# A change to a kernel

A Trainium2 kernel in raw Bass. Each change is traced through the code before it is run; then its result is given, and at the end why.

## The inputs

From the reference program:

~~~python
D_MODEL = 1024
BATCH = 1
SEQ = 512
DEPTH = 2
DEC_BATCH = 8
DEC_SEQ = 16
PAST_LEN = 512
CHUNK = 64
Q_BLOCK = 128
N_A_LAYERS = max(1, DEPTH // 2)
N_B_LAYERS = DEPTH - N_A_LAYERS
HD_A = 64
H_A = D_MODEL // (2 * HD_A)
QA = H_A * 2 * HD_A
HD_B = 64
H_B = D_MODEL // HD_B
QB = H_B * HD_B
ROT_DIM = HD_A // 4
ROPE_THETA = 500000.0
D_FF = 2816
RMS_EPS = 1e-6
FORGET_BIAS_INIT = 2.0
kernel_name = 'yoco_diff_fox_macaron_stream_step'
_drawn_inputs = setup_inputs
def setup_inputs(seed: int = 0) -> dict:
    key = jax.random.key(seed)
    ks = jax.random.split(key, 22)
    D = D_MODEL
    def nrm(k, shape, scale):
        return scale * jax.random.normal(k, shape, dtype=jnp.float32)
    return {
        'x_prompt': nrm(ks[0], (BATCH, SEQ, D), 1.0),
        'x_sample': nrm(ks[1], (DEC_BATCH, DEC_SEQ, D), 1.0),
        'cache_a_k': nrm(ks[2], (N_A_LAYERS, DEC_BATCH, PAST_LEN, H_A, 2, HD_A), 1.0),
        'cache_a_v': nrm(ks[3], (N_A_LAYERS, DEC_BATCH, PAST_LEN, H_A, 2 * HD_A), 1.0),
        'cache_b_k': nrm(ks[4], (DEC_BATCH, PAST_LEN, H_B, HD_B), 1.0),
        'cache_b_v': nrm(ks[5], (DEC_BATCH, PAST_LEN, H_B, HD_B), 1.0),
        'cache_b_logf': jax.nn.log_sigmoid(FORGET_BIAS_INIT + nrm(ks[6], (DEC_BATCH, PAST_LEN, H_B), 1.0)),
        'g_norm': 1.0 + nrm(ks[7], (DEPTH, 3, D), 0.02),
        'w_ffn_gate': nrm(ks[8], (DEPTH, 2, D, D_FF), D ** -0.5),
        'w_ffn_up': nrm(ks[9], (DEPTH, 2, D, D_FF), D ** -0.5),
        'w_ffn_down': nrm(ks[10], (DEPTH, 2, D_FF, D), D_FF ** -0.5),
        'w_qkv_a': nrm(ks[11], (N_A_LAYERS, D, 3 * QA), D ** -0.5),
        'lambda_a': nrm(ks[12], (N_A_LAYERS, 4, HD_A), 0.1),
        'g_sub_a': 1.0 + nrm(ks[13], (N_A_LAYERS, 2 * HD_A), 0.02),
        'w_o_a': nrm(ks[14], (N_A_LAYERS, QA, D), QA ** -0.5),
        'g_kv_b': 1.0 + nrm(ks[15], (D,), 0.02),
        'w_kv_b': nrm(ks[16], (D, 2 * QB), D ** -0.5),
        'w_f_b': nrm(ks[17], (D, H_B), D ** -0.5),
        'b_f_b': FORGET_BIAS_INIT + nrm(ks[18], (H_B,), 0.1),
        'w_q_b': nrm(ks[19], (N_B_LAYERS, D, QB), D ** -0.5),
        'w_o_b': nrm(ks[20], (N_B_LAYERS, QB, D), QB ** -0.5),
        'g_final': 1.0 + nrm(ks[21], (D,), 0.02),
    }
def setup_inputs(seed=0):
    import zlib
    import numpy as np
    out = dict(_drawn_inputs(seed))
    spreads = {}
    factors = {'g_sub_a': 4.038,
     'g_kv_b': 7.941,
     'g_final': 20.743,
     'cache_b_logf': 8.188,
     'b_f_b': 3.409}
    for name, (base, spread) in spreads.items():
        noise = np.random.default_rng([zlib.crc32(name.encode()), seed]).standard_normal(out[name].shape)
        drawn = base * np.exp(spread * noise) if base else spread * noise
        out[name] = __import__('jax').numpy.asarray(drawn.astype(out[name].dtype))
    for name, factor in factors.items():
        out[name] = (out[name] * factor).astype(out[name].dtype)
    return out
~~~

## The kernel

This version passes the check below. Parts that the changes do not touch are left out, as marked.

~~~python
from contextlib import ExitStack, contextmanager
from functools import partial
import concourse.bass as bass
from concourse import mybir
F32 = mybir.dt.float32
F32R = mybir.dt.float32r
BF16 = mybir.dt.bfloat16
ALU = mybir.AluOpType
ACT = mybir.ActivationFunctionType
AX = mybir.AxisListType.X
P = 128
D = 1024
KB = D // P
NP, DB, DS = 512, 8, 16
# ... lines 15 to 20 left out
PAST = 512
PB = PAST // P
PAIR = 8
# ... lines 24 to 52 left out
def products(sets):
    order = []
    for s in sets:
        more = s > sets[0]
# ... lines 57 to 59 left out
class Plan:
# ... lines 61 to 67 left out
        self.tiles("oa", SQ_TILES, 1)
# ... lines 69 to 105 left out
    def ffn(self, f):
        for g, pairs in enumerate(GROUPS):
            sets, turned = sets_of(f, g), self.loads % 2
# ... lines 109 to 129 left out
PLAN = Plan()
UNIT, LOAD = PLAN.unit, PLAN.load
BASE = {name: UNIT[name, 0] for name in ("qkv", "oa", "kv", "wf", "kv_rest", "qb", "ob")}
# ... lines 133 to 138 left out
def x_orders():
    plain = (by_block("5", "764"), by_block("15", "y26734"), by_block("15", "62734")[:-5] + [(x, 3) for x in "26734"])
    blocks = [("x", k) for k in range(KB)]
# ... lines 142 to 156 left out
FINAL = [(0, 0, 0), (1, 0, 1), (0, 1, 2), (1, 1, 3), (0, 2, 6), (1, 2, 4), (0, 3, 7), (1, 3, 0), (0, 4, 1), (1, 4, 2)]
# ... lines 158 to 170 left out
def yoco_stream_step(nc, x_prompt, x_sample, cache_a_k, cache_a_v, cache_b_k, cache_b_v, cache_b_logf,
# ... lines 172 to 175 left out
    with ExitStack() as ctx:
# ... lines 177 to 183 left out
        def sem(name):
            if name not in sems:
                sems[name] = ctx.enter_context(nc.semaphore(name))
            return sems[name]
# ... lines 188 to 195 left out
        R1 = sb("R1", [P, 14144])
# ... lines 197 to 212 left out
        PS = ctx.enter_context(nc.psum_tensor("PS", [P, 8, 512], F32))
# ... lines 214 to 256 left out
            half, i = {"W11": (0, 0), "S3": (0, 1), "W21": (0, 1), "W12": (1, 0), "S4": (1, 0), "W22": (1, 1)}[role]
            return set_at(f, g, s)[half].rearrange("p (k i m) -> p k i m", k=4, i=2)[:, :, i, :]
# ... lines 259 to 265 stand in the diff
        qh = R1[:, 8960:14080].rearrange("p (h t) -> p h t", h=PAIR)
        queries = {"A": R1[:, 8192:8448].rearrange("p (h m) -> p h m", h=PAIR),
                   "B": vreg[:, 4352:4608].rearrange("p (h m) -> p h m", h=PAIR)}
        FS = R1[:, 8192:8832], rB[:, :]
# ... lines 270 to 307 left out
        def wide(bank, n=T):
# ... lines 309 to 320 left out
        def mask(at, n=P, rows=slice(0, P)):
# ... lines 322 to 333 left out
        w_loaded2 = [sem("w2_loaded0"), sem("w2_loaded1")]
        w_hi_made, w_split, w_used = sem("w_hi_made"), sem("w_split"), sem("w_used")
# ... lines 336 to 344 stand in the diff
            sp.dma_start(cst[:, IDENT:IDENT + P], shape_consts[:, IDENT:IDENT + P]).then_inc(sem("ident_in"), 16)
            def tile(unit, slot, view, src):
                sp.wait_ge(w_split, unit - 1)
                sp.dma_start(view, src).then_inc(w_loaded[slot], 16)
            def set_load(f, g, s, parts=(0, 1)):
# ... lines 350 to 352 left out
                for part in parts:
# ... lines 354 to 357 left out
                    rows = w[part * 512:(part + 1) * 512, at:at + 2 * P].rearrange("(k p) m -> p k m", p=P)
                    sp.dma_start(set_at(f, g, s)[part].rearrange("p (k m) -> p k m", k=4), rows).then_inc(landed, 16)
# ... lines 360 to 362 left out
            def load_constants():
                sp.dma_start(cst[:, K_SPREAD:K_COMP0], shape_consts[:, SPREAD:STEP + DS]).then_inc(setup_in, 16)
                sp.dma_start(cst[:, K_COMP0:NKEPT], shape_consts[:, COMP0:NCONST]).then_inc(setup_in, 16)
                for c in range(2):
                    rows = slice(64 * c, 64 * c + 64)
                    sp.dma_start(mask_in[rows, 0:3 * P], shape_consts[0:64, IDENT:IDENT + 3 * P]).then_inc(setup_in, 16)
                    sp.dma_start(mask_in[rows, 3 * P:5 * P], shape_consts[64:P, IDENT:IDENT + 2 * P]).then_inc(setup_in, 16)
                sp.dma_start(mask_in[0:DB, 5 * P:6 * P], new_mask.rearrange("o (b k) -> (o b) k", b=DB)).then_inc(setup_in, 16)
# ... lines 371 to 373 left out
            def load_ffn(f):
                l, j = f // 2, f % 2
                done = 0
                for g, pairs in enumerate(GROUPS):
# ... lines 378 to 382 left out
                    rows = w_ffn_down[l, j][done * 2 * P:(done + pairs) * 2 * P, :]
# ... lines 384 to 390 left out
            def load_square(w, name, free=None, f=None):
                base, s, first = BASE[name], SLOT[name], 0
                if free is not None:
# ... lines 394 to 400 left out
                    sp.wait_ge(w_used, base + 1)
# ... lines 402 to 407 left out
            def load_rows(w, base, par, n_tiles, first=0):
                with sp.Fori(0, n_tiles) as n:
                    for u in range(4):
                        s = (par + u) % 2
# ... lines 412 to 421 stand in the diff
                        for to, of in ((key_block(g, PB), slice(PAST, T)), (slice(P * g, P * g + PAST), slice(0, PAST))):
                            src = f_scr[h:h + 8, of].rearrange("h (o n) -> h o n", o=1)
                            sp.dma_start(forget_at(b, g)[:, to], src.to_broadcast([8, DS, of.stop - of.start])).then_inc(sem("f_in" + x), 16)
                def rows(p):
                    if f_scr is not None:
                        for c in range(2):
# ... lines 428 to 467 stand in the diff
                sp.dma_start(xN[:, 4, at], x_sample[:, :, at].rearrange("b t d -> (b t) d")).then_inc(x_in[c], 16)
# ... lines 469 to 474 left out
            load_square(w_o_a[0], "oa", ((w_used, BASE["oa"] - 1), (sem("pt_readyA"), PAIR * 4 - 1)), 1)
            load_ffn(1)
            load_rows(w_kv_b, BASE["kv"], SLOT["kv"], 1)
            sp.wait_ge(w_used, BASE["kv"])
# ... lines 479 to 487 left out
            sp.wait_ge(w_used, BASE["qb"])
# ... lines 489 to 501 left out
        def _(pool):
            made = [0]
            def split(unit, slot, words, landed, made_by_now=None):
                pool.wait_ge(w_loaded[slot], landed)
                pool.wait_ge(w_used, unit - 1)
# ... lines 507 to 545 left out
        def _(pe):
            def flip(dst, src, rows=P):
                return pe.transpose(dst, src, cst[0:rows, IDENT:IDENT + rows])
            def half_flip(dst, src, r):
                rows = slice(64 * r, 64 * r + 64)
                return pe.transpose(dst, src[rows], cst[rows, IDENT + 64 * r:IDENT + 64 * r + 64])
# ... lines 552 to 640 left out
            def ffn_sets(f, g, free=None, unseeded=(), stat=None, stat_at=None):
                sets = sets_of(f, g)
                for s in sets:
                    i, first, more = PLAN.set[f, g, s], s == sets[0], s > sets[0]
# ... lines 645 to 671 left out
            def ffn_down(f, g, n, hooks=None):
# ... lines 673 to 676 left out
                blocks = [hidden_at(f, b) for b in range(n)]
# ... lines 678 to 748 left out
            def token_tile(name, n, seen, norm, between=None, hooks={}):
                at = BASE[name] + n * ROW_TILES
                for u in range(4):
# ... lines 752 to 770 left out
                    last.then_inc(w_used, 1)
# ... lines 772 to 782 left out
            def tail_flips(x, w, half):
# ... lines 784 to 787 left out
                for j in range(4):
                    h = half * 4 + j
                    last = flip(PS[:, 7, j * P:(j + 1) * P], nat[:, w, TB - 1, h * P:(h + 1) * P])
                last.then_inc(sem("heads_turned"), 1)
            def flips(x, w):
                calls = []
                for half in range(2):
# ... lines 795 to 805 stand in the diff
                    return
                n = h * 4 + blocks[0]
                if n >= 1:
                    pe.wait_ge(sem(("exp_done" if x == "A" else "nb_ready") + x), n)
                for t in blocks:
                    at = score_columns(t)
                    for c in range(2):
                        rows = slice(64 * c, 64 * c + 64)
                        pe.matmul(PS[:, c, at], qh[rows, h, t * P:(t + 1) * P], kT[rows, h, 0:(t + 1) * P], start=True, stop=False)
                    for c in range(2):
                        rows = slice(64 * c, 64 * c + 64)
                        out = PS[:, c, at.stop - P:at.stop]
                        if x == "A":
                            last = pe.matmul(out, mask(M_EYE0, P, rows), mask(M_CHUNKED, P, rows), start=False, stop=True)
                        else:
                            pe.matmul(out, mask(M_EYE0, P, rows), mask(M_CAUSAL0, P, rows), start=False, stop=False)
                            last = pe.matmul(out, mask(M_EYE1, P, rows), mask(M_CAUSAL1, P, rows), start=False, stop=True)
                last.then_inc(sem("s_ready" + x), len(blocks))
# ... lines 824 to 834 stand in the diff
                            pe.wait_ge(sem("os_readB"), b - 1)
# ... lines 836 to 848 stand in the diff
                    pe.wait_ge(sem("p_ready" + x), n + 1)
                    if t == 0 and h > 0:
                        pe.wait_ge(sem("o_read" + x), h)
                        pe.wait_ge(sem("os_read" + x), h)
                    if n >= 1:
                        pe.wait_ge(sem("pt_read" + x), n)
                    for c in parts:
                        for k in range(t + 1):
                            at = (c * (t + 1) + k) * 64
                            for r in range(2):
                                last = half_flip(PS[:, 5 + r, at:at + 64], probs(x, t)[:, c, k * P:(k + 1) * P], r)
                    last.then_inc(sem("pt_ready" + x), 1)
# ... lines 861 to 880 left out
                def output_flips(h):
# ... lines 882 to 886 left out
                    for t in range(PB):
                        last = flip(PS[:, 7, t * P:(t + 1) * P], On[:, t * P:(t + 1) * P])
# ... lines 889 to 895 stand in the diff
                    if b >= 1:
# ... lines 897 to 915 left out
                def stream_turn(b):
                    pe.wait_ge(sem("sexp_done" + x), b * 2 + 2)
                    for g in range(2):
                        for k in range(PB):
                            for r in range(2):
                                at = (4 * g + k) * 64
                                last = half_flip(PS[:, 2 + 2 * r, at:at + 64], (t0, t1)[g][:, key_block(g, k)], r)
                    last.then_inc(sem("pd_ready" + x), 1)
                def stream_turn_new(b):
                    for r in range(2):
                        pe.wait_ge(sem(f"pd_read{x}{r}"), b * 2 + 1)
                    for g in range(2):
                        for r in range(2):
# ... lines 929 to 935 stand in the diff
                        for k in range(PB + 1):
                            for j in range(4):
                                e = slice((4 * g + j) * P, (4 * g + j + 1) * P)
                                v = Vc[:, k, e] if k < PB else vN[:, TB - 1, e]
                                last = pe.matmul(PS[32 * j:32 * j + 32, 2 + 2 * g, 0:P], (t2, sqacc)[g][:, k * P + 32 * j:k * P + 32 * j + 32], v,
                                                 start=(k == 0), stop=(k == PB), tile_position=(0, 32 * j), skip_group_check=True)
                        last.then_inc(sem("pv_ready" + x), 1)
                def stream_sums(b):
                    if b < 0:
                        return
                    pe.wait_ge(sem("pt_readA"), b * 4 + 4)
                    for g in range(2):
                        pe.wait_ge(sem(f"oN_readyA{g}"), b + 1)
                        last = pe.matmul(PS[:, 5, g * P:(g + 1) * P], cst[:, K_SPREAD:K_SPREAD + P], oN[:, g, :], start=True, stop=True)
                    last.then_inc(sem("streams_summed"), 1)
                def stream_flips(b):
                    if b < 0:
                        return
                    if x == "A":
                        pe.wait_ge(sem("oN_scaled"), b + 1)
                        for g in range(2):
                            last = flip(PS[:, 5, g * P:(g + 1) * P], oN[:, g, :])
                    else:
                        pe.wait_ge(sem("pt_readB"), b * 4 + 4)
                        for g in range(2):
                            pe.wait_ge(sem(f"oN_readyB{g}"), b + 1)
                        for g in range(2):
                            for r in range(2):
                                last = half_flip(PS[:, 6 + r, 64 * g:64 * g + 64], oN[:, g, :], r)
                    last.then_inc(sem("os_turned" + x), 1)
                if x == "A":
                    prompt_scores(x, 0, (0, 1))
                    pe.wait_ge(sem("rows_read"), 6 * TB + 2)
# ... lines 969 to 990 stand in the diff
                    stream_sums(PAIR - 1)
                    output_rows(PAIR - 1)
                    stream_flips(PAIR - 1)
                    return partial(output_flips, PAIR - 1)
                else:
# ... lines 996 to 1017 stand in the diff
                for _ in range(n):
# ... lines 1019 to 1023 left out
            flip(PS[:, 0, 0:65], gN[0:65, :], 65).then_inc(sem("g_turned"), 1)
            def x_flips(k):
# ... lines 1026 to 1029 left out
                for g, blocks in enumerate((range(0, 4), range(4, 5))):
# ... lines 1031 to 1034 left out
                    bank = 7 if g else 4 + k % 3
# ... lines 1036 to 1061 left out
            down("oa", KB, act_hi, act_lo, lambda k: (sem("oA_split"), k + 1), opening={6: last_head})
# ... lines 1063 to 1105 left out
            def y_flips(n):
                half, t, bank = FINAL[n]
# ... lines 1108 to 1128 left out
        def _(act):
# ... lines 1130 to 1230 left out
            def copy_rows(f, g, s, n):
                i, done = PLAN.set[f, g, s], (f * len(GROUPS) + g + (f >= 1) + (f >= 3)) * KB
                of, to = s % 2, (4 + s % 2, 6, 7)[n - 1]
# ... lines 1234 to 1268 left out
            def ffn_sets(f, g, mean=None):
                sets, n = sets_of(f, g), 2 * GROUPS[g]
                for s in sets:
                    more, next_one = s > sets[0], s + 1 in sets
# ... lines 1273 to 1320 left out
            def heads(x, dst, h, n):
                for h in range(h, h + n):
                    heads_read[0] += 1
                    act.wait_ge(sem("heads_turned"), heads_read[0])
                    act.activation(dst[:, h, 0:NP], PS[:, 5 + h % 2, :], ACT.Copy).then_inc(sem("heads_read"), 1)
            def tail_heads(x, dst, half):
                heads_read[0] += 1
                act.wait_ge(sem("heads_turned"), heads_read[0])
                act.activation(dst[:, 4 * half:4 * half + 4, NP:T], PS[:, 7, :].rearrange("p (h n) -> p h n", h=4),
                               ACT.Copy).then_inc(sem("heads_read"), 1)
# ... lines 1331 to 1334 left out
            def kv_highs(x, u=None, ks=range(4)):
                if u is not None:
                    act.wait_ge(w_used, BASE["kv_rest"] + 2 * ROW_TILES + u + 1)
                for k in ks:
                    x_high(2, 3, x, k)
            def first_keys(x, bank):
                for h in range(PAIR):
                    act.wait_ge(sem("kt_ready" + x), h + 1)
                    act.activation(kTc[:, h, :], PS[:, bank + h % 2, :], ACT.Copy).then_inc(sem("first_read" + x), 1)
            def tail_rows(tile, at):
                for t in range(2, TB):
                    if t < TB - 1:
                        act.wait_ge(sem("row_done"), tile * (TB - 1) + t + 1)
                    else:
                        act.wait_ge(w_used, at)
                    last = act.activation(vN[:, t, 512:1024], PS[:, t, :], ACT.Copy, scale=r_col[:, t:t + 1])
                last.then_inc(sem("tail_rows_read"), 1)
            def attend(x):
                pT, parts = turned_probs[x], 1 if x == "A" else 2
                def exps(h, t):
                    if h == PAIR:
                        return
                    at, n = score_columns(t), h * 4 + t
                    act.wait_ge(sem("nb_ready" + x), n + 2 if t == 0 else n + 1)
                    s = row_stats(t)
                    for c in range(2):
                        p = probs(x, t)[:, c, :]
                        total = s[:, 4 + c:5 + c] if x == "B" or c == 1 else ost[:, h % 2 * 4 + t:h % 2 * 4 + t + 1]
                        last = act.activation(p, PS[:, c, at] if x == "A" else p, ACT.Exp, bias=s[:, 2 + c:3 + c],
                                              scale=SCALE if x == "A" else 1.0, accum_out=total)
                    last.then_inc(sem("exp_done" + x), 1)
                def turned(h, t):
                    if h < 0:
                        return
                    act.wait_ge(sem("pt_ready" + x), h * 4 + t + 1)
                    if h >= 1:
                        act.wait_ge(sem("o_ready" + x), h)
                    for r in range(2):
                        at = t * P + 64 * r
                        last = act.activation(pT[:, :, 0:t + 1, at:at + 64],
# ... lines 1375 to 1388 stand in the diff
                        p, s = (t0, t1)[g], st[:, 2 + g, :]
# ... lines 1390 to 1392 left out
                def differences(b):
                    act.wait_ge(sem("pd_ready" + x), b * 2 + 1)
                    act.activation(turned_half(0), PS[:, 2, :].rearrange("p (g k q) -> p g k q", g=2, q=64), ACT.Copy).then_inc(
                        sem(f"pd_read{x}0"), 1)
                def new_differences(b):
                    act.wait_ge(sem("pd_ready" + x), b * 2 + 2)
                    act.activation(tt[:, 2:4, PAST:PAST + 64], PS[:, 2, 0:P].rearrange("p (g q) -> p g q", g=2), ACT.Copy).then_inc(
                        sem(f"pd_read{x}0"), 1)
                def result(b):
                    act.wait_ge(sem("pv_ready" + x), b * 2 + 1)
                    if b >= 1:
                        act.wait_ge(sem("os_turned" + x), b)
                    act.wait_ge(sem("norm_ready" + x), b + 1)
                    act.activation(oN[:, 0, :], PS[:, 2, 0:P], ACT.Copy, scale=st[:, 2, 6:7]).then_inc(sem(f"oN_ready{x}0"), 1)
# ... lines 1407 to 1432 left out
                def high(h):
# ... lines 1434 to 1437 left out
                    act.activation(act_hi[:, h, :], oT[:, h, :], ACT.Copy).then_inc(sem(f"o{x}_hi"), 1)
                exps(0, 0)
                exps(0, 1)
                if x == "A":
                    for i in range(PAIR):
                        turned(i - 1, 3)
                        if i:
                            exps(i, 0)
                            exps(i, 1)
# ... lines 1447 to 1466 stand in the diff
                    high(0)
# ... lines 1468 to 1474 left out
                    tile_high("oa", 1)
                    high(PAIR - 1)
                else:
                    for i in range(PAIR):
# ... lines 1479 to 1495 stand in the diff
                        high(h)
# ... lines 1497 to 1502 left out
            for k in range(KB):
                act.wait_ge(sem("x_turned"), 2 * k + 1)
                act.activation(xT[:, k, 0:NP], PS[:, 4 + k % 3, :], ACT.Copy).then_inc(sem("x_evac_act"), 1)
# ... lines 1506 to 1526 left out
            def first_high(n):
                act.wait_ge(sem("first_hidden"), n + 1)
                act.activation(hidden_at(0, n)[0], tt[:, 2 + n, :], ACT.Copy).then_inc(sem("first_high"), 1)
# ... lines 1530 to 1555 left out
            rows = "l b (t p) h c d -> p (l b t) (h c d)"
            act.dma_start(ak_prompt.rearrange(rows, p=P), nat[:, 1, 0:4, :]).then_inc(stored, 16)
            act.dma_start(ak_sample.rearrange("l b t h c d -> (l b t) (h c d)"), nat[:, 1, 4, :]).then_inc(stored, 16)
# ... lines 1559 to 1566 stand in the diff
            act.wait_ge(sem("tail_rows_read"), 1)
# ... lines 1568 to 1616 left out
            act.dma_start(bv_sample.rearrange("b t h d -> (b t) (h d)"), vN[:, 4, :]).then_inc(stored, 16)
# ... lines 1618 to 1625 stand in the diff
            finish_sets(4, 3, 5, 13, "ob")
# ... lines 1627 to 1634 left out
            def y_out(n):
                half, t, bank = FINAL[n]
                act.wait_ge(sem("y_turned"), n + 1)
                act.activation(vN[:, t, half * 512:half * 512 + 512], PS[:, bank, :], ACT.Copy, scale=r_col[:, t:t + 1]).then_inc(
# ... lines 1639 to 1651 left out
        def _(dve):
# ... lines 1653 to 1803 left out
            def y_out(n):
                half, t, bank = FINAL[n]
# ... lines 1806 to 1849 left out
            def ffn_sets(f, g, root):
                sets, n = sets_of(f, g), 2 * GROUPS[g]
                for s in sets:
                    more, next_one = s > sets[0], s + 1 in sets
# ... lines 1854 to 1934 left out
            def queries_out(m):
                dve.wait_ge(w_used, BASE["qb"] + 1 + m)
                dve.tensor_tensor(halves(qh[:, m, :]), pair(2 + m % 2), halves(rB[:, :]), ALU.mult).then_inc(sem("q_read"), 1)
            def attend(x):
# ... lines 1939 to 1946 left out
                def peaks(h, blocks):
                    if h == PAIR:
                        return
                    dve.wait_ge(sem("s_ready" + x), h * 4 + blocks[-1] + 1)
                    if x == "B":
                        dve.wait_ge(sem(f"row_in{h % 2}"), (h // 2) * 32 + 32)
                    for t in blocks:
                        last = score_peaks(h, t)
                    last.then_inc(step, 1)
                    dve.wait_ge(step, count.next())
                    s = st[:, 0:2, :] if blocks[0] == 0 else st[:, blocks[0] + 2:blocks[0] + 3, :]
                    dve.tensor_scalar(s[:, :, 2:4], s[:, :, 0:2], -SCALE if x == "A" else -1.0, None, ALU.mult).then_inc(
                        sem("nb_ready" + x), len(blocks))
                def combine(h, t):
# ... lines 1961 to 1973 left out
                    else:
                        dve.reciprocal(s[:, 4:6], s[:, 4:6]).then_inc(step, 1)
# ... lines 1976 to 1981 stand in the diff
                        s = st[:, 2 + g, :]
# ... lines 1983 to 1996 left out
                        dve.tensor_scalar(s[:, 2:3], s[:, 0:1], -SCALE if x == "A" else -1.0, None, ALU.mult).then_inc(
                            sem("snb_ready" + x), 1)
                def stream_norms(b):
                    dve.wait_ge(sem("sexp_done" + x), b * 2 + 2)
                    total, factor = st[:, 2:4, 4:5], st[:, 2:4, 6:7]
                    if x == "B":
                        dve.reciprocal(factor, total).then_inc(sem("norm_readyB"), 1)
                        return
                    dve.reciprocal(total, total).then_inc(step, 1)
                    dve.wait_ge(step, count.next())
                    dve.tensor_scalar(factor, total, comp, None, ALU.mult).then_inc(sem("norm_readyA"), 1)
                def differences(b):
                    dve.wait_ge(sem("pd_ready" + x), b * 2 + 1)
                    dve.tensor_copy(turned_half(1), PS[:, 4, :].rearrange("p (g k q) -> p g k q", g=2, q=64)).then_inc(
                        sem(f"pd_read{x}1"), 1)
                def new_differences(b):
                    dve.wait_ge(sem("pd_ready" + x), b * 2 + 2)
                    for r in range(1 if x == "A" else 0, 2):
                        at = PAST + 64 * r
                        dve.tensor_copy(tt[:, 2:4, at:at + 64], PS[:, 2 + 2 * r, 0:P].rearrange("p (g q) -> p g q", g=2)).then_inc(
                            sem(f"pd_read{x}{r}"), 1)
                def result(b):
                    if b >= 1:
                        dve.wait_ge(sem("os_turned" + x), b)
                    dve.wait_ge(sem("norm_ready" + x), b + 1)
                    for g in range(1 if x == "A" else 0, 2):
                        dve.wait_ge(sem("pv_ready" + x), b * 2 + g + 1)
                        dve.tensor_scalar(oN[:, g, :], PS[:, 2 + 2 * g, 0:P], st[:, 2 + g, 6:7], None, ALU.mult).then_inc(
                            sem(f"oN_ready{x}{g}"), 1)
# ... lines 2026 to 2031 left out
                def stream_output(b):
# ... lines 2033 to 2039 left out
                    else:
                        src = PS[:, 6:8, 0:P].rearrange("p r (g j c q) -> p g r j c q", g=2, j=2, c=2)
                        to = oT[:, :, at].rearrange("p (g r j) q -> p g r j q", g=2, r=2)
# ... lines 2043 to 2053 left out
                def sums(h):
# ... lines 2055 to 2060 left out
                    dve.reduce_sum(ost[:, 8:12], Sq.rearrange("p (t e) -> p t e", t=PB), AX).then_inc(step, 1)
                    dve.wait_ge(step, count.next())
                    dve.tensor_tensor(add, add, ost[:, 8:12], ALU.add).then_inc(sem("on_summed"), 1)
                def scale_rows(h):
# ... lines 2065 to 2068 left out
                    rows = On.rearrange("p (t e) -> p t e", t=PB)
                    dve.tensor_tensor(rows, rows, r, ALU.mult).then_inc(sem("on_scaled"), 1)
# ... lines 2071 to 2083 left out
                if x == "B":
                    peaks(0, (0, 1))
                    queries_out(KB - 1)
                dve.memset(queries[x], 0.0).then_inc(sem("qbd_clear" + x), 1)
                if x == "A":
                    peaks(0, (0, 1))
# ... lines 2090 to 2111 stand in the diff
                    stream_output(PAIR - 1)
                    for h in range(3):
# ... lines 2114 to 2119 left out
                    dve.wait_ge(w_split, UNIT["oa", 1])
                    tile_low("oa", 1)
                    output_columns(PAIR - 1)
                    low_part(PAIR - 1)
                else:
                    combine(0, 0)
# ... lines 2126 to 2138 stand in the diff
                        result(i)
                        combine(i + 1, 0)
# ... lines 2141 to 2411 left out
~~~

## The check

Each version is built for the chip and then run in the instruction-level simulator with its race detector on. The run must end, and the outputs must be finite and agree with the reference within bounds. A version can fail by a data race, a semaphore race, a deadlock, NaN or inf, wrong values, a read of memory that it has not written, or a refusal by the build. The simulator fills memory that was never written with NaN and refuses most reads of bytes that still belong to an earlier tile.

## Change 1, to the kernel above

~~~diff
--- before.py
+++ after.py
@@ -259,7 +259,7 @@
         gate_t, up_t = (tt[:, 2 * i:2 * i + 2, :].rearrange("p a n -> p (a n)").rearrange("p (q t) -> p q t", q=4) for i in range(2))
         T1, T2 = slice(0, HT), slice(HT, T)
         nat = R1[:, 0:2 * TB * D].rearrange("p (w t c) -> p w t c", w=2, t=TB)
-        Knat = R1[:, 0:4096].rearrange("p (s k c) -> p s k c", s=2, k=PB)
+        Knat = R1[:, 0:4096].rearrange("p (k c) -> p k c", k=PB)
         kTc = R1[:, 4096:8192].rearrange("p (h k) -> p h k", h=PAIR)
         Vc = vreg[:, 0:4096].rearrange("p (k c) -> p k c", k=PB)
         oN = vreg[:, 4096:4352].rearrange("p (g m) -> p g m", g=2)
@@ -336,9 +336,11 @@
         w_cast, w_summed = sem("w_cast"), sem("w_summed")
         setup_in, stored = sem("setup_in"), sem("stored")
         key_rows = {"A": cache_a_k[0].rearrange("b t h c d -> b t (h c d)"), "B": cache_b_k.rearrange("b t h d -> b t (h d)")}
-        def load_keys(queue, x, b, s):
-            queue.dma_start(Knat[:, s], key_rows[x][b, :, s * 512:(s + 1) * 512].rearrange("(k p) c -> p k c", p=P)).then_inc(
+        def load_first_keys(queue, x, s):
+            queue.dma_start(Knat[:, 2 * s:2 * s + 2, :], key_rows[x][0, 256 * s:256 * s + 256, :].rearrange("(k p) c -> p k c", p=P)).then_inc(
                 sem(f"k_in{x}{s}"), 16)
+        def keys_landed(b, k):
+            return 16 + (b - 1) * 32 + (k // 2 + 1) * 16
         block = ctx.enter_context(nc.Block())
         @block.sync
         def _(sp):
@@ -412,10 +414,15 @@
                         tile(base + n * 4 + u, s, raw[s][:, 0:1024].rearrange("p (k m) -> p k m", k=2),
                              w[u * 256:(u + 1) * 256, bass.ds(n * 512 + first * 512, 512)].rearrange("(k p) m -> p k m", p=P))
             def load_attention(x, vc, f_scr):
-                def keys(b, s):
-                    load_keys(sp, x, b, s)
-                def values(b):
-                    sp.dma_start(Vc, vc[b].rearrange("(k p) c -> p k c", p=P)).then_inc(sem("v_in" + x), 16)
+                def keys(b, k):
+                    at = sem(f"k_in{x}{k % 2}")
+                    sp.wait_ge(at, keys_landed(b, k) - 16)
+                    sp.dma_start(Knat[:, k, :], key_rows[x][b, k * P:(k + 1) * P, :]).then_inc(at, 16)
+                def values(b, blocks):
+                    for k in blocks:
+                        if k >= 2:
+                            sp.wait_ge(sem("v_in" + x), b * 64 + (k - 1) * 16)
+                        sp.dma_start(Vc[:, k, :], vc[b][k * P:(k + 1) * P, :]).then_inc(sem("v_in" + x), 16)
                 def forget(b, g):
                     if f_scr is not None:
                         h = b * HB + g * 8
@@ -428,40 +435,46 @@
                             h = p * 2 + c
                             sp.dma_start(FP[:, p % 2, c, :], f_prompt_scr[h:h + 1, :].to_broadcast([P, NP])).then_inc(
                                 sem(f"row_in{p % 2}"), 16)
-                sp.wait_ge(sem("kt_ready" + x), 4)
-                keys(1, 0)
                 if x == "A":
+                    sp.wait_ge(w_used, BASE["oa"])
+                    values(0, range(PB))
+                    sp.wait_ge(sem("kt_readyA"), 8)
+                    for k in range(PB):
+                        keys(1, k)
                     tile(BASE["oa"], SLOT["oa"], *cols(w_o_a[0], SLOT["oa"], 0))
-                    sp.wait_ge(sem("kt_readyA"), 8)
+                else:
+                    sp.wait_ge(sem("kt_readyB"), 8)
+                    keys(1, 0)
                     keys(1, 1)
-                    sp.wait_ge(w_used, BASE["oa"])
-                else:
                     sp.wait_ge(w_used, BASE["ob"] - 1)
                     rows(0)
                     forget(0, 0)
+                    keys(1, 2)
+                    keys(1, 3)
                     sp.wait_ge(sem("sq_used"), 4 * KB)
                     forget(0, 1)
                     rows(1)
-                    sp.wait_ge(sem("kt_readyB"), 8)
-                    keys(1, 1)
                     sp.wait_ge(w_used, BASE["ob"])
-                values(0)
+                    values(0, range(PB))
                 for i in range(DB - 1):
+                    more = i + 2 < DB
                     if f_scr is not None:
                         sp.wait_ge(sem("biased" + x), i * 2 + 2)
                         forget(i + 1, 0)
                         forget(i + 1, 1)
-                    if i + 2 < DB:
-                        sp.wait_ge(sem("kt_ready" + x), (i + 1) * 8 + 4)
-                        keys(i + 2, 0)
-                    if f_scr is not None and i + 2 < PAIR:
-                        sp.wait_ge(sem("nb_ready" + x), i * 4 + 4)
-                        rows(i + 2)
+                    for k in range(3):
+                        if more:
+                            sp.wait_ge(sem("kt_ready" + x), (i + 1) * 8 + 2 * k + 2)
+                            keys(i + 2, k)
+                        if k == 1 and f_scr is not None and i + 2 < PAIR:
+                            sp.wait_ge(sem("nb_ready" + x), i * 4 + 4)
+                            rows(i + 2)
                     sp.wait_ge(sem("pv_ready" + x), i * 2 + 2)
-                    values(i + 1)
-                    if i + 2 < DB:
+                    values(i + 1, (0, 1))
+                    if more:
                         sp.wait_ge(sem("kt_ready" + x), (i + 1) * 8 + 8)
-                        keys(i + 2, 1)
+                        keys(i + 2, 3)
+                    values(i + 1, (2, 3))
             for c in range(4):
                 at = slice(256 * c, 256 * c + 256)
                 sp.dma_start(xN[:, 0:4, at], x_prompt[0][:, at].rearrange("(t p) d -> p t d", p=P)).then_inc(x_in[c], 16)
@@ -795,11 +808,12 @@
                     calls += [partial(head_flips, x, w, h) for h in range(4 * half, 4 * half + 4)] + [partial(tail_flips, x, w, half)]
                 return calls
             def first_keys(x, h, bank):
-                pe.wait_ge(sem(f"k_in{x}{h // 4}"), 16)
+                for s in range(2):
+                    pe.wait_ge(sem(f"k_in{x}{s}"), 16)
                 if h >= 2:
                     pe.wait_ge(sem("first_read" + x), h - 1)
                 for k in range(PB):
-                    last = flip(PS[:, bank, k * P:(k + 1) * P], Knat[:, h // 4, k, (h % 4) * P:(h % 4 + 1) * P])
+                    last = flip(PS[:, bank, k * P:(k + 1) * P], Knat[:, k, h * P:(h + 1) * P])
                 last.then_inc(sem("kt_ready" + x), 1)
             def prompt_scores(x, h, blocks):
                 if h == PAIR:
@@ -824,11 +838,11 @@
             def attend(x):
                 parts = range(1 if x == "A" else 2)
                 pT, qbd = turned_probs[x], queries[x]
-                def key_pair(b, j):
+                reads, first_reads = (5, 2) if x == "A" else (4, 1)
+                def key_turn(b, j):
                     if b == DB:
                         return
-                    if j % 2 == 0:
-                        pe.wait_ge(sem(f"k_in{x}{j // 2}"), b * 16 + 16)
+                    pe.wait_ge(sem(f"k_in{x}{j % 2}"), keys_landed(b, j))
                     if j == 0:
                         pe.wait_ge(sem("sexp_doneA" if x == "A" else "biasedB"), b * 2)
                         if x == "B" and b >= 2:
@@ -836,13 +850,10 @@
                         if x == "A" and b >= 3:
                             pe.wait_ge(sem("columns_readA"), b - 2)
                     else:
-                        pe.wait_ge(sem("pairs_read" + x), (b - 1) * 4 + j)
-                    for h in range(2):
-                        at = (2 * j + h) % 4 * P
-                        for k in range(PB):
-                            for r in range(2):
-                                to = (4 * h + k) * 64
-                                last = half_flip(PS[:, 3 + 4 * r, to:to + 64], Knat[:, j // 2, k, at:at + P], r)
+                        pe.wait_ge(sem("keys_read" + x), (b - 1) * reads + first_reads + j - 1)
+                    for h in range(PAIR):
+                        for r in range(2):
+                            last = half_flip(PS[:, 3 + 4 * r, 64 * h:64 * h + 64], Knat[:, j, h * P:(h + 1) * P], r)
                     last.then_inc(sem("kt_ready" + x), 2)
                 def turn(h, t):
                     n = h * 4 + t
@@ -889,7 +900,7 @@
                     last.then_inc(sem("on_turned"), 1)
                 def stream_scores(b):
                     if b >= 1:
-                        pe.wait_ge(sem("pairs_read" + x), 4 * b)
+                        pe.wait_ge(sem("keys_read" + x), reads * b)
                     else:
                         pe.wait_ge(sem("first_read" + x), PAIR)
                     pe.wait_ge(sem("q_staged" + x), 2 * b + 2)
@@ -929,7 +940,7 @@
                             last = half_flip(PS[:, 2 + 2 * r, 64 * g:64 * g + 64], (t0, t1)[g][:, key_block(g, PB)], r)
                     last.then_inc(sem("pd_ready" + x), 1)
                 def stream_values(b):
-                    pe.wait_ge(sem("v_in" + x), b * 16 + 16)
+                    pe.wait_ge(sem("v_in" + x), b * 64 + 64)
                     for r in range(2):
                         pe.wait_ge(sem(f"pd_read{x}{r}"), b * 2 + 2)
                     for g in range(2):
@@ -969,22 +980,22 @@
                     pe.wait_ge(sem("tail_rows_read"), 1)
                     for i in range(PAIR):
                         stream_scores(i)
+                        stream_sums(i - 1)
+                        prompt_scores(x, i, (2,))
                         output_flips(i - 2)
-                        stream_sums(i - 1)
                         output_rows(i - 1)
                         stream_flips(i - 1)
-                        prompt_scores(x, i, (2,))
+                        key_turn(i + 1, 0)
+                        stream_turn(i)
                         turn(i, 0)
-                        key_pair(i + 1, 0)
-                        stream_turn(i)
+                        key_turn(i + 1, 1)
+                        stream_turn_new(i)
+                        prompt_scores(x, i, (3,))
                         turn(i, 1)
-                        key_pair(i + 1, 1)
-                        prompt_scores(x, i, (3,))
-                        stream_turn_new(i)
+                        key_turn(i + 1, 2)
+                        stream_values(i)
                         turn(i, 2)
-                        key_pair(i + 1, 2)
-                        stream_values(i)
-                        key_pair(i + 1, 3)
+                        key_turn(i + 1, 3)
                         prompt_scores(x, i + 1, (0, 1))
                         turn(i, 3)
                     output_flips(PAIR - 2)
@@ -996,22 +1007,22 @@
                     prompt_scores(x, 0, (2,))
                     for i in range(PAIR):
                         stream_scores(i)
+                        stream_flips(i - 1)
                         output_columns(i - 1)
-                        stream_flips(i - 1)
+                        key_turn(i + 1, 0)
                         prompt_scores(x, i, (3,))
                         turn(i, 0)
-                        key_pair(i + 1, 0)
                         stream_turn(i)
                         turn(i, 1)
-                        key_pair(i + 1, 1)
+                        key_turn(i + 1, 1)
+                        prompt_scores(x, i + 1, (0, 1))
+                        stream_turn_new(i)
                         turn(i, 2)
-                        stream_turn_new(i)
-                        key_pair(i + 1, 2)
-                        prompt_scores(x, i + 1, (0, 1))
+                        key_turn(i + 1, 2)
                         stream_values(i)
-                        key_pair(i + 1, 3)
+                        key_turn(i + 1, 3)
+                        turn(i, 3)
                         prompt_scores(x, i + 1, (2,))
-                        turn(i, 3)
                     stream_flips(PAIR - 1)
                     output_columns(PAIR - 1)
             def keep_busy(n):
@@ -1375,14 +1386,14 @@
                                               PS[:, 5 + r, 0:parts * (t + 1) * 64].rearrange("p (c k q) -> p c k q", c=parts, q=64),
                                               ACT.Copy)
                     last.then_inc(sem("pt_read" + x), 1)
-                def key_pair(b, j):
+                def key_turn(b, j):
                     if b == DB:
                         return
                     act.wait_ge(sem("kt_ready" + x), b * 8 + 2 * j + 2)
-                    for r in range(2):
-                        last = act.activation(kTc[:, 2 * j:2 * j + 2, :].rearrange("p h (k r q) -> p r (h k) q", k=PB, r=2)[:, r],
-                                              PS[:, 3 + 4 * r, :].rearrange("p (n q) -> p n q", q=64), ACT.Copy)
-                    last.then_inc(sem("pairs_read" + x), 1)
+                    for r in range(1 if x == "A" and j == 0 else 2):
+                        at = j * P + 64 * r
+                        last = act.activation(kTc[:, :, at:at + 64], PS[:, 3 + 4 * r, :].rearrange("p (h q) -> p h q", q=64), ACT.Copy)
+                    last.then_inc(sem("keys_read" + x), 1)
                 def stream_exps(b):
                     for g in range(2):
                         act.wait_ge(sem("snb_ready" + x), b * 2 + g + 1)
@@ -1447,20 +1458,20 @@
                         stream_squares(i - 1)
                         stream_roots(i - 1)
                         stream_exps(i)
+                        exps(i, 2)
+                        key_turn(i + 1, 0)
+                        differences(i)
+                        turned(i, 0)
+                        key_turn(i + 1, 1)
                         squares(i - 1)
-                        turned(i, 0)
-                        key_pair(i + 1, 0)
-                        exps(i, 2)
-                        differences(i)
+                        new_differences(i)
                         turned(i, 1)
+                        key_turn(i + 1, 2)
+                        exps(i, 3)
+                        result(i)
+                        turned(i, 2)
+                        key_turn(i + 1, 3)
                         roots(i - 1)
-                        key_pair(i + 1, 1)
-                        new_differences(i)
-                        turned(i, 2)
-                        exps(i, 3)
-                        key_pair(i + 1, 2)
-                        result(i)
-                        key_pair(i + 1, 3)
                     turned(PAIR - 1, 3)
                     stream_squares(PAIR - 1)
                     stream_roots(PAIR - 1)
@@ -1479,17 +1490,17 @@
                         turned(i - 1, 3)
                         exps(i, 2)
                         stream_exps(i)
+                        key_turn(i + 1, 0)
                         turned(i, 0)
-                        key_pair(i + 1, 0)
                         differences(i)
+                        key_turn(i + 1, 1)
                         turned(i, 1)
-                        key_pair(i + 1, 1)
+                        exps(i, 3)
+                        key_turn(i + 1, 2)
                         turned(i, 2)
-                        exps(i, 3)
-                        key_pair(i + 1, 2)
                         exps(i + 1, 0)
+                        key_turn(i + 1, 3)
                         exps(i + 1, 1)
-                        key_pair(i + 1, 3)
                     tile_high("ob", 0)
                     turned(PAIR - 1, 3)
                     for h in range(PAIR):
@@ -1559,8 +1570,8 @@
             all_heads("A", kT)
             act.wait_ge(stored, STORED["ak"])
             all_heads("A", qh)
-            load_keys(act, "A", 0, 0)
-            load_keys(act, "A", 0, 1)
+            load_first_keys(act, "A", 0)
+            load_first_keys(act, "A", 1)
             first_keys("A", 5)
             tail_rows(5, BASE["oa"])
             act.wait_ge(sem("rows_read"), 6 * TB + 2)
@@ -1618,8 +1629,8 @@
             ffn(2)
             act.preload_act_table_set("natural_log_exp_and_others")
             finish(3, 2, 4, 12, nb=((2, 3), 6 * P))
-            load_keys(act, "B", 0, 0)
-            load_keys(act, "B", 0, 1)
+            load_first_keys(act, "B", 0)
+            load_first_keys(act, "B", 1)
             root(pair(0))
             first_keys("B", 2)
             attend("B")
@@ -1976,6 +1987,11 @@
                         dve.wait_ge(step, count.next())
                         dve.tensor_scalar(p0, p0, s[:, 4:5], None, ALU.mult)
                         dve.tensor_scalar(p1, p1, s[:, 5:6], None, ALU.mult).then_inc(sem("p_readyB"), 1)
+                def first_uppers(b):
+                    if b == DB:
+                        return
+                    dve.wait_ge(sem("kt_readyA"), b * 8 + 2)
+                    dve.tensor_copy(kTc[:, :, 64:P], PS[:, 7, :].rearrange("p (h q) -> p h q", q=64)).then_inc(sem("keys_readA"), 1)
                 def stream_peaks(b):
                     dve.wait_ge(sem("ss_ready" + x), b + 1)
                     for g in range(2):
@@ -2090,22 +2106,23 @@
                     for i in range(PAIR):
                         combine(i, 0)
                         stream_peaks(i)
+                        peaks(i, (2,))
                         output_columns(i - 2)
                         stream_scale(i - 1)
-                        combine(i, 1)
                         output_rows(i - 1)
                         stream_output(i - 1)
-                        peaks(i, (2,))
+                        first_uppers(i + 1)
+                        differences(i)
+                        combine(i, 1)
                         stream_norms(i)
-                        differences(i)
+                        new_differences(i)
+                        peaks(i, (3,))
+                        combine(i, 2)
                         sums(i - 1)
-                        combine(i, 2)
+                        result(i)
+                        combine(i, 3)
+                        peaks(i + 1, (0, 1))
                         scale_rows(i - 1)
-                        peaks(i, (3,))
-                        new_differences(i)
-                        combine(i, 3)
-                        result(i)
-                        peaks(i + 1, (0, 1))
                     output_columns(PAIR - 2)
                     stream_scale(PAIR - 1)
                     output_rows(PAIR - 1)
@@ -2126,13 +2143,13 @@
                     for i in range(PAIR):
                         peaks(i, (2,))
                         stream_peaks(i)
+                        stream_output(i - 1)
                         output_columns(i - 1)
-                        stream_output(i - 1)
                         combine(i, 1)
+                        peaks(i, (3,))
+                        stream_norms(i)
+                        differences(i)
                         combine(i, 2)
-                        peaks(i, (3,))
-                        differences(i)
-                        stream_norms(i)
                         new_differences(i)
                         peaks(i + 1, (0, 1))
                         combine(i, 3)
~~~

### Trace

1. Hunks, in order.
- `Knat`: from two 512-column halves to four key blocks of 1024 columns, the same 4096 columns of `R1`.
- `load_first_keys` and `keys_landed`: `k_in{x}0` and `k_in{x}1`.
- `load_attention`: keys per 128-row block, `values(b, blocks)` on `v_in` with new waits, SP order.
- `first_keys`: waits on both `k_in`.
- PE `key_turn`: banks 3 and 7, `keys_read`, `kt_ready`.
- `stream_scores` and `stream_values`: counts `reads * b` and `b * 64 + 64`.
- PE, ACT and DVE loops for A and B reordered; ACT `key_turn`; DVE `first_uppers`.

2. Does the new layout put the keys in the right columns? `Knat[:, j, h*P:(h+1)*P]` rows `64r..64r+63` are flipped to `PS[:, 3+4r, 64h:64h+64]`; eight heads fill 512 fp32, exactly one bank. ACT writes `kTc[:, :, j*128+64r : +64]`. For j=3, r=1 that is columns 448 to 511, the last keys. The layout is right.

3. Can key loads confuse their counts? First loads bring each `k_in` to 16. `keys_landed(1,0)` is 32, (1,2) is 48, (2,0) is 64, and (7,2) is 16+192+32=240. Before each load SP executes `sp.wait_ge(at, keys_landed(b, k) - 16)`: 16, 32, 48. So one increment per semaphore is in flight, and each PE wait names one load. Overwriting is guarded by `kt_ready`: 8 after the first keys, then 10, 12, 14, 16, with SP waiting `(i+1)*8+2k+2` before block k is replaced. This closes.

4. Does `keys_readA` mix ACT and DVE badly? ACT gives one per j and DVE gives one for j=0, so five per b. PE for j=1, b=1 waits `0*5+2+0` = 2. ACT's j=1 increment needs the `kt_ready` from that same PE turn, so the first two increments can only be the ACT lower half and `first_uppers`. For j=3 the wait is 4, and `stream_scores(1)` waits 5. B has four per b and waits 1, 2, 3, then 4. ACT reads bank 3 while DVE reads bank 7, and they write columns 0 to 63 and 64 to 127, so there is no conflict.

5. Can banks 3 and 7 be overwritten too soon? `key_turn(b,0)` waits `sexp_doneA` at 2b and, from b=3, `columns_readA` at b-2, which covers `output_flips(b-3)`, still ahead of it on PE. B keeps `os_readB` at b-1. Bank 5 is kept by `os_readA` in `turn(h, 0)`. The lines giving the stream score banks are left out; the visible waits cover the reads.

6. Does the A reorder form a cycle? In iteration i PE does scores, sums, `prompt_scores(i,2)`, `output_flips(i-2)`, rows, flips, key 0. DVE does `peaks(i,2)` before `output_columns(i-2)` and `stream_scale(i-1)`, in that same order. ACT `exps(i,2)` needs only that peak. `squares(i-1)` on ACT follows key turn 1, and DVE `output_rows(i-1)` comes earlier than anything that waits on it. DVE `sums(i-1)` follows `new_differences` and `combine(i,2)`. `turn(i,2)` needs `turned(i,1)`, which ACT reaches after `new_differences`. `peaks(i+1,(0,1))` follows `combine(i,3)`, whose `exps(i,3)` precedes ACT `result(i)`. No cycle shows for i=0, a middle trip, or i=7, where turns for b=8 return.

7. Does B form one? PE `prompt_scores(i+1,(0,1))` waits `nb_readyB` at 4i+4, given by `peaks(i,3)`, whose scores precede `turn(i,0)` on PE. ACT's key 1, `turned(i,1)`, `exps(i,3)`, key 2, `turned(i,2)` are each enabled by earlier PE work. `peaks(i+1,(0,1))` rewrites probabilities 0 and 1 only after scores PE issues after `turn(i,1)`. SP's `rows(i+2)` waits `nb_ready` at 4i+4, independent of it. No cycle and no overwrite is visible.

8. Values: may one wait be met by different increments? The lines are `if k >= 2:`, `sp.wait_ge(sem("v_in" + x), b * 64 + (k - 1) * 16)` and `sp.dma_start(Vc[:, k, :], ...).then_inc(sem("v_in" + x), 16)`. For b=0, SP issues block 0 and block 1 with nothing between them; both add 16 to `v_inA`. Then it waits for 16 before block 2. Block 0's increment, block 1's increment, or part of each can supply that 16.

9. Is there an order between those two that closes it? The Trainium skill's DMA page says completion is not FIFO per issuing engine and that a threshold shared by two in-flight DMAs can pass on the later one's early engine completions; it asks for one semaphore per in-flight slot. Issue order on SP thus does not close it. At k=3 the wait is 32 with blocks 0, 1 and 2 possibly outstanding, again any two. For b=1, `values(1, (0, 1))` then `values(1, (2, 3))` waits 64+16=80 with both 80 and 96 in flight; the intervening `kt_ready` wait orders neither.

10. Does the ambiguity damage data? The blocks write disjoint parts of `Vc`, and PE waits `b * 64 + 64`, the full total, before reading. The next b starts after `pv_ready` of the previous one, whose PE wait had the total. So data is sound, yet the intermediate wait is still one that different increments can meet. The key loads avoid this by splitting on parity; the values do not.

11. Early `values(0)` for A: it now waits for `w_used` at `BASE["oa"]` but no longer for `kt_readyA` 8. Which earlier users share `vreg[:, 0:4096]` lies in lines left out; nothing printed shows a reader past that count.

12. Weighing: layout, key counts, banks and engine orders hold up. The one standing fault is the `v_in` throttle at 16 and 32, present from the first trip on every schedule, since two DMAs are always in flight on the semaphore when it is waited on. The forecast is a semaphore race, with some doubt whether two loads on one queue count as unordered.

Verdict before the run: it fails with a semaphore race (chance of passing: 35 in 100).

### Result

The version failed with a semaphore race.

~~~text
SemaphoreRace: SP (I-350) waits for semaphore $116 v_inA >= 16, which can be met by SP (I-347) (incremented it to 16) and also by SP (I-348) (incremented it to 32): on hardware the wait may pass after either.
~~~

## Trying a fix

Steps 8 and 9 already find this. I-350 is SP's wait for `v_inA` >= 16 before block 2; I-347 and I-348 load blocks 0 and 1, bringing 16 and 32. The repair counts blocks by parity, on two semaphores that A and B share, since the pool spares no extra pair.

~~~diff
--- before.py
+++ after.py
@@ -421,7 +421,8 @@
                 def values(b, blocks):
                     for k in blocks:
+                        at = sem(f"v_block{k % 2}")
                         if k >= 2:
-                            sp.wait_ge(sem("v_in" + x), b * 64 + (k - 1) * 16)
-                        sp.dma_start(Vc[:, k, :], vc[b][k * P:(k + 1) * P, :]).then_inc(sem("v_in" + x), 16)
+                            sp.wait_ge(at, (b + (DB if x == "B" else 0)) * 32 + 16)
+                        sp.dma_start(Vc[:, k, :], vc[b][k * P:(k + 1) * P, :]).then_inc(at, 16)
                 def forget(b, g):
                     if f_scr is not None:
@@ -941,5 +942,6 @@
                     last.then_inc(sem("pd_ready" + x), 1)
                 def stream_values(b):
-                    pe.wait_ge(sem("v_in" + x), b * 64 + 64)
+                    for s in range(2):
+                        pe.wait_ge(sem(f"v_block{s}"), (b + (DB if x == "B" else 0)) * 32 + 32)
                     for r in range(2):
                         pe.wait_ge(sem(f"pd_read{x}{r}"), b * 2 + 2)
~~~

Each semaphore has one load outstanding: SP waits for 16 past the trip's base before the second load of a parity, PE for 32 on both. A ends at 8 * 32 = 256, where B starts, and 512 is the highest count, as before. Two names replace two, so the pool holds. Trips are ordered by `pv_ready`, A before B by `w_used`. The risk left is a hidden fault in the reordered loops or the earlier `values(0)`. Chance of passing: 73 in 100.

The patched version passed the check.

The pass confirms that the parity counts remove the race, with two value loads still able to overlap and the change's loops and load order kept, though no hunk was tested alone; the patched version was not run on a chip. It cures the fault. Two statements of the try, "the pool spares no extra pair" and "A before B by `w_used`", rest on lines left out.

## Why change 1 failed

An increment that a wait does not count is safe when it is ordered after the wait or after the increments counted; the second load's is ordered after neither. The Trainium skill's DMA page gives the ground: completion is not FIFO per issuing engine. Before the change, one `values(b)` DMA per batch left nothing to confuse.

On a chip the early pass would only issue block 2 sooner. The blocks are disjoint, and PE waits for `b * 64 + 64`, the full count, before reading `Vc`, so the printed code points to no harm (not run).

The trace in hindsight. The forecast was right. Steps 8 and 9 decided it; step 10 rightly kept the damage question apart. Step 12 is false in "two DMAs are always in flight on the semaphore when it is waited on": at k=3 up to three may be outstanding, as step 9 says, and a load may already have landed; the fault is that nothing orders them. The result settles its doubt whether two loads on one queue count as unordered: they do. Step 5 (stream score banks) and step 11 (earlier users of `vreg`) rested on left-out lines; the pass of the patched version, with the same `values` order and loops, shows no simulator fault there.

To carry over. When one DMA on a semaphore is split into several, check at each intermediate wait that every increment it does not count is ordered after the wait or after the increments it counts. Issue order on one queue does not give that order. Keeping one load in flight per semaphore gives it, and so does issuing the uncounted loads only after the wait.
